# A change to a kernel

A Trainium2 kernel in Tile for eight cores. Each change is traced through the code before it is run; then its result is given, and at the end why.

## The inputs

From the reference program:

~~~python
D_MODEL = 1024
BATCH = 1
SEQ = 256
DEPTH = 1
CHUNK = 64
N_META = 16
Q_BLOCK = 128
HEAD_DIM = 64
N_HEADS_FOX = 8
N_HEADS_SB = 8
WIDTH_FOX = N_HEADS_FOX * HEAD_DIM
WIDTH_SB = N_HEADS_SB * HEAD_DIM
D_FF = 2816
CONV_WIDTH = 3
EPS = 1e-6
SPLIT_SIZES = (WIDTH_FOX, WIDTH_FOX, WIDTH_FOX, N_HEADS_FOX,
               WIDTH_SB, WIDTH_SB, WIDTH_SB, D_MODEL, D_MODEL)
PROJ_WIDTH = sum(SPLIT_SIZES)
SPLIT_POINTS = tuple(sum(SPLIT_SIZES[:i + 1]) for i in range(len(SPLIT_SIZES) - 1))
PLE_DIM = 256
N_DIFF_HEADS = 8
DIFF_HEAD_DIM = 64
DIFF_V_DIM = 2 * DIFF_HEAD_DIM
N_RET_HEADS = 4
RET_KEY_DIM = 128
RET_VAL_DIM = 2 * RET_KEY_DIM
D_FF_2 = 4 * D_MODEL
RET_CHUNK = 128
DIFF_QK_W = N_DIFF_HEADS * 2 * DIFF_HEAD_DIM
DIFF_V_W = N_DIFF_HEADS * DIFF_V_DIM
RET_QK_W = N_RET_HEADS * RET_KEY_DIM
RET_V_W = N_RET_HEADS * RET_VAL_DIM
D_IN = sum(IN_SPLITS)
_drawn_inputs = setup_float32
def setup_float32(seed=0):
    out = dict(first_inputs(seed))
    for name, value in second_inputs(seed + 1).items():
        if name != "x":
            out[name + "_2"] = value
    return out
def setup_float32(seed=0):
    import zlib
    import numpy as np
    out = dict(_drawn_inputs(seed))
    spreads = {}
    factors = {'conv_b': 3.039,
     'g_mix_2': 5.298,
     'lam_q1_2': 200.0,
     'lam_k1_2': 5.993,
     'lam_q2_2': 40.84,
     'lam_k2_2': 23.877,
     'g_diff_sub_2': 190.3,
     'g_ret_sub_2': 37.996,
     'g_mlp_2': 13.837,
     'g_ple_2': 200.0,
     'w_ple_gate_2': 31.568,
     'p_2': 8.0,
     'w_ple_2': 8.0}
    for name, (base, spread) in spreads.items():
        noise = np.random.default_rng([zlib.crc32(name.encode()), seed]).standard_normal(out[name].shape)
        drawn = base * np.exp(spread * noise) if base else spread * noise
        out[name] = __import__('jax').numpy.asarray(drawn.astype(out[name].dtype))
    for name, factor in factors.items():
        out[name] = (out[name] * factor).astype(out[name].dtype)
    return out
def setup_inputs():
    return {k: jnp.asarray(v).astype(jnp.bfloat16) for k, v in setup_float32(0).items()}
~~~

## The kernel

This version passes the check below. Parts that the changes do not touch are left out, as marked.

~~~python
import ml_dtypes
import numpy as np
import concourse.bass as bass
from concourse import mybir
F = mybir.dt.float32
H = mybir.dt.float16
B = mybir.dt.bfloat16
ACT = mybir.ActivationFunctionType
OP = mybir.AluOpType
AX = mybir.AxisListType
ALL = ("core_a", "core_b", "hbm")
GROUPS = [list(range(8))]
EPS = 1e-6
NEG = -1e30
NT = 272
NQ = 258
Q0 = 14
NS = 256
FF = 352
DEPTH = 4
GRP = ((0, 128), (128, 128), (256, 96))
KT = ((0, 128), (128, 128), (256, 16))
TMP = {"gq": 2, "e": 3, "sp": 3, "a": 3, "g": 2, "ta": 1, "tb": 1, "u": 3, "tp": 1, "tq": 1, "ge": 2, "sq": 3, "sqr": 1, "sqh": 2, "us2": 1, "t_": 2, "pe": 3, "pTs": 3,
       "relu": 2, "ot": 2, "st": 2, "dg": 3, "hp": 4, "r": 2, "hgx": 3, "hgh": 6, "h": 2, "m": 2, "stg": 2, "w2": 1, "wff": 1, "w1": 1, "tt": 2, "rs": 2, "rg": 2, "new": 2}
def input_shard_spec():
    return {
        "w_o_fox": (None, None, ALL),
        "w_o_sb": (None, None, ALL),
        "w_down": (None, ALL, None),
        "w_branch_diff_2": (None, None, ALL),
        "w_branch_ret_2": (None, None, ALL),
        "w_ff1_2": (None, None, ALL),
        "w_ff2_2": (None, ALL, None),
    }
# ... lines 35 to 61 left out
def kernel(tc, ins, outs):
    nc = tc.nc
    V, S, G, T, DMA = nc.vector, nc.scalar, nc.gpsimd, nc.tensor, nc.sync
# ... lines 65 to 72 left out
    with tc.sbuf_pool(name="sb", bufs=1) as P, tc.psum_pool(name="ps", bufs=8) as PS, \
            tc.manual_schedule(engines={mybir.EngineType.PE, mybir.EngineType.Activation, mybir.EngineType.DVE, mybir.EngineType.SP, mybir.EngineType.Pool}):
        uid = [0]
        def sb(shape, dt, name=None, **kw):
            uid[0] += 1
            tag = "hgx" if name in ("o1g", "mg", "payg", "junk", "hgt") else "hgh" if name in ("hga", "part", "rec") else "w2" if name == "wpg" else "wff" if name in ("fing", "wout") else "w1" if name == "wout2" else name
            if tag in TMP:
                kw = dict(tag=tag, bufs=TMP[tag])
            return P.tile(shape, dt, name=f"{name or 't'}_{uid[0]}", **kw)
        def ps(dt=F):
            uid[0] += 1
            return PS.tile([128, 512 if dt == F else 1024], dt, name=f"ps_{uid[0]}", tag="ps")
        mark = sb([1, 1], F, 'mark')
        sent = []
        def exchange(items):
            with tc.collective(replica_groups=GROUPS, shared_outs=[d for d, _, _, _ in items], sems=len(items)) as cc:
                incs = []
                for sem, (d, s, kind, pat) in zip(cc.sems, items):
                    incs.append(cc.remote_dma_broadcast_einops(d, s, remote_sem=sem, sizes={"j": 8} if "j" in pat else None, **{kind: pat}))
                src = items[-1][1]
                sent[:] = [G.tensor_copy(mark[0:1, 0:1], src[0:1, 0:1, 0] if len(src.shape) == 3 else src[0:1, 0:1])]
                for sem, inc, (d, s, kind, pat) in zip(cc.sems, incs, items):
                    cc.wait_inc(sem, inc, acquire=[d])
        SLOT = "R p f -> S p R f"
        PERM = "R (a j) f -> S (R a) j f"
        A2A = "R p S f -> S p R f"
        SROW = "R p f -> S (R p) f"
        chain = []
        held = []
        def hold(x_):
            held.append(x_)
        def bulk(out_, in_):
            d = DMA.dma_start(out=out_, in_=in_)
            after = [x_.ins.name for x_ in held] + ([chain[-DEPTH].ins.name] if len(chain) >= DEPTH else [])
            for nm in after:
                tc.add_manual_dep(d.ins, nm, mybir.DependencyInfo(mybir.DependencyClass.Sync, mybir.DependencyReason.DATA), reason="load window")
            held.clear()
            chain.append(d)
# ... lines 111 to 120 left out
        S.dma_start(out=xt[16:128, 0, :], in_=x[0, 0:112, :])
        S.dma_start(out=cit[:], in_=ci_t[:, :])
        S.dma_start(out=xt[:, 1, :], in_=x[0, 112:240, :])
# ... lines 124 to 126 left out
        S.dma_start(out=rows0[:], in_=ng[0, 0, :].rearrange("(k p) -> k p", p=128))
# ... lines 128 to 137 left out
        for i, base in enumerate((3080, 4104)):
            DMA.dma_start(out=w1[:, :, 385 + i * 128:513 + i * 128], in_=win[:, :, ds(pid * 128 + base, 128)])
        idb, sbm, fxm = cit[:, 0:128], cbt[:, 0:128], cbt[:, 128:288]
        idh, utri, ucum = cht[:, 0:128], cht[:, 128:256], cht[:, 256:528]
        bf_own = sb([1, 1], B, "bf")
# ... lines 143 to 167 left out
        V.memset(ones_b[:], 1.0)
        def warm(n):
            if n:
                w_ = ps()
                for _ in range(n):
                    T.matmul(w_[:, 0:512], ones_b[:, 0:128], ones_b[:], start=True, stop=True)
        warm(8)
        S.preload_act_table_set("natural_log_exp_and_others")
        epsc = sb([128, 1], F, "epsc")
        V.memset(epsc[:], EPS)
        r0t = sb([128, 3], F, "r0t")
        V.memset(r0t[:], 1.0)
# ... lines 180 to 182 left out
        V.memset(ones_h[:], 1.0)
        mean_b = sb([128, 128], B, "mean_b")
        V.memset(mean_b[:], 1.0 / 1024)
        neg_h = sb([128, 128], H, "neg_h")
        V.memset(neg_h[:], -1.0)
# ... lines 188 to 194 left out
        ssq = sb([128, 1], F, "ssq")
        S.activation(junk[:], xt[:, 0, :], ACT.Square, accum_out=r0t[:, 0:1])
        S.activation(junk[:, 0:128], xq[:], ACT.Square, accum_out=ssq[:])
        V.scalar_tensor_tensor(junk2[:], xt[:, 1, :], 1.0, xt[:, 1, :], OP.mult, OP.mult, accum_out=r0t[:, 1:2])
        pr = ps(B)
        pts = [ps(B) for _ in range(7)]
        g0 = sb([128, 8], F, "g0")
        def xpose(t, ks):
            o, n = KT[t]
            for k in ks:
                T.transpose(pts[k][:, o:o + n], xt[0:n, t, k * 128:(k + 1) * 128], idb[0:n, 0:n])
        xpose(0, range(7))
        T.transpose(pr[:, 0:8], rows0[:], idb[0:8, 0:8])
        V.tensor_copy(g0[:], pr[:, 0:8])
        xpose(1, range(7))
# ... lines 210 to 213 left out
        def gain(k):
            if k in (1, 3, 7):
                S.activation(hg[:, k, :], pts[k][:, 0:NT], ACT.Copy, scale=g0[:, k:k + 1])
            else:
                V.tensor_scalar(hg[:, k, :], pts[k][:, 0:NT], g0[:, k:k + 1], None, OP.mult)
# ... lines 219 to 221 left out
        T.matmul(psq[0:16, 0:1], sel[:], ssq[:], start=True, stop=True)
        S.activation(r0t[:, 0:2], r0t[:, 0:2], ACT.Ln, scale=1.0 / 1024, bias=epsc[:, 0:1])
        S.activation(r0t[0:16, 2:3], psq[0:16, 0:1], ACT.Ln, scale=1.0 / 1024, bias=epsc[0:16, 0:1])
        S.activation(r0t[:], r0t[:], ACT.Exp, scale=-0.5)
        dgs = []
        for t, (o, n) in enumerate(KT):
            dg = sb([128, 128], H, "dg")
            V.tensor_scalar(dg[0:n, 0:n], idb[0:n, 0:n], r0t[0:n, t:t + 1], None, OP.mult)
            dgs.append(dg)
        def proj(dst, w, c0, n, rhs, lo, hi):
            for k in range(8):
                T.matmul(dst[0:n, 0:hi - lo], w[:, k, c0:c0 + n], rhs[:, k, lo:hi], start=k == 0, stop=k == 7)
# ... lines 234 to 236 left out
        def kproj(ks):
            for k in ks:
                T.matmul(pk[:, 0:NT], w1[:, k, 128:256], hg[:, k, :], start=k == 0, stop=k == 7)
# ... lines 240 to 258 left out
        for t, (o, n) in enumerate(KT):
            V.scalar_tensor_tensor(fcol[0:n, t:t + 1], pvs[0:n, t * 129 + 128:t * 129 + 129], r0t[0:n, t:t + 1], bff[0:n, :], OP.mult, OP.add)
        V.tensor_scalar(v1[:, 0, :], pvs[:, 0:128], r0t[:, 0:1], None, OP.mult)
        V.tensor_scalar(v1[:, 1, :], pvs[:, 129:257], r0t[:, 1:2], None, OP.mult)
        zr = ((0, 0, 128, Q0), (1, 115, 128, 1), (2, 243, 16, 1))
        zps = []
        for t, q0, n, m0 in zr:
# ... lines 266 to 268 left out
            T.matmul(z[0:n, 0:w], k1[64:128, t * 128:t * 128 + n], q1[64:128, q0:NQ], start=True, stop=False)
            T.matmul(z[0:n, 0:mw], idb[0:n, 0:n], sbm[0:n, m0:m0 + mw], start=False, stop=True)
            zps.append(z)
        fs = []
        for i in range(3):
            L = (128, 256, 272)[i]
            s_ = ps()
            T.matmul(s_[0:86, 0:L], q1[0:64, i * 86:(i + 1) * 86], k1[0:64, 0:L], start=True, stop=False, skip_group_check=True)
            c0 = Q0 + 86 * i
            T.matmul(s_[0:86, c0:L], idb[0:86, 0:86], fxm[0:86, 0:L - c0], start=False, stop=False, skip_group_check=True)
            fs.append(s_)
        es = [sb([128, NQ], F, "e") for _ in zr]
        fa = sb([128, 3], F, "fa")
        lfb = sb([128, 3, 86], H, "lfb")
        def zop(i, fn, src, **kw):
            t, q0, n, m0 = zr[i]
            S.activation(es[i][0:n, 0:NQ - q0], src[i][0:n, 0:NQ - q0], fn, **kw)
        zop(0, ACT.Abs, zps)
        S.activation(fa[:], fcol[:], ACT.Abs)
        zop(1, ACT.Abs, zps)
        S.activation(fa[:], fa[:], ACT.Exp, scale=-1.0)
        zop(2, ACT.Abs, zps)
        S.activation(fa[:], fa[:], ACT.Ln, bias=1.0)
        for fn, kw in ((ACT.Exp, dict(scale=-1.0)), (ACT.Ln, dict(bias=1.0))):
            for i in range(3):
                zop(i, fn, es, **kw)
        V.scalar_tensor_tensor(lfb[:], fcol[:, :, None].broadcast_to([128, 3, 86]), 0.0, fa[:, :, None].broadcast_to([128, 3, 86]), OP.min, OP.subtract)
        for i in range(3):
            L = (128, 256, 272)[i]
# ... lines 298 to 302 left out
        def softplus(i):
            t, q0, n, m0 = zr[i]
            sps[i] = sb([128, NQ], H, "sp")
            V.scalar_tensor_tensor(sps[i][0:n, 0:NQ - q0], zps[i][0:n, 0:NQ - q0], 0.0, es[i][0:n, 0:NQ - q0], OP.max, OP.add)
        def rowmax(i):
            L = (128, 256, 272)[i]
            mx = sb([128, 1], F, f"mx{i}")
            V.tensor_reduce(mx[0:86, :], fs[i][0:86, 0:L], AX.X, OP.max, negate=True)
            mxs.append(mx)
        rowmax(0)
# ... lines 313 to 320 left out
        def gproj(i, ks):
            for k in ks:
                T.matmul(pgs[i][:, 0:NQ], w1[:, k, 385 + i * 128:513 + i * 128], hg[:, k, Q0:NT], start=k == 0, stop=k == 7)
# ... lines 324 to 330 left out
        for i in range(3):
            L = (128, 256, 272)[i]
            pe = sb([128, NT], H, "pe")
            sm = sb([128, 1], F, f"sm{i}")
            S.activation(pe[0:86, 0:L], fs[i][0:86, 0:L], ACT.Exp, bias=mxs[i][0:86, 0:1], accum_out=sm[0:86, 0:1])
            pes.append(pe)
            sms.append(sm)
        av = [None] * 3
        for t, q0, n, m0 in reversed(zr):
            a = sb([128, NQ], H, "a")
            S.activation(a[0:n, 0:NQ - q0], zps[t][0:n, 0:NQ - q0], ACT.Exp)
            av[t] = a
        dgh = []
        def normed(i):
            dg = sb([128, 128], H, f"dgh{i}")
            V.tensor_scalar(dg[0:86, 0:86], idb[0:86, 0:86], sms[i][0:86, 0:1], None, OP.mult)
            dgh.append(dg)
        V.reciprocal(sms[0][0:86, :], sms[0][0:86, :])
        normed(0)
        V.reciprocal(sms[1][0:86, :], sms[1][0:86, :])
        V.tensor_scalar(v1[0:16, 2, :], pvs[0:16, 258:386], r0t[0:16, 2:3], None, OP.mult)
        normed(1)
        V.reciprocal(sms[2][0:86, :], sms[2][0:86, :])
        normed(2)
        pT = [ps(), ps(), ps()]
# ... lines 356 to 375 left out
        def load_up(ps_):
            for kk, h in ps_:
                bulk(wup[:, kk * 4:kk * 4 + 4, h, :], wu[:, kk * 4:kk * 4 + 4, ds(pid * FF + h * 2816, FF)])
        o1g = sb([128, 8, NQ], H, "o1g")
        exchange([(o1g[:], o1[:], "repeat", SLOT)])
        hold(sent[0])
        for kk in (3, 4, 5, 6, 7):
            bulk(wout[:, kk, :], wout_src[:, kk, :])
        def sigmoids(pss, r, n):
# ... lines 385 to 389 left out
            gg, uu = g[:, 0:c, 0:n], u_[:, 0:c, 0:n]
            V.tensor_scalar(gg, gg, -40.0, None, OP.max)
            S.activation(uu, gg, ACT.Exp, scale=-1.0)
            S.activation(uu, uu, ACT.Ln, bias=1.0)
            o_ = sb([128, c, n], F, "sg")
            S.activation(o_[:], uu, ACT.Exp, scale=-1.0)
            return [o_[:, i, :] for i in range(c)]
        pgs = [p_[:, 0:NQ] for p_ in pgs]
        sg = sigmoids(pgs, r0[:, Q0:NT], NQ)
        T.transpose(pr2[:, 0:58], rows[:], idb[0:58, 0:58])
        gc = sb([128, 58], F, "gc")
        V.tensor_copy(gc[:], pr2[:, 0:58])
        gdiff, gret = gc[:, 56:57], gc[:, 57:58]
        gpost = sb([128, 2, 8], F, "gpost")
        V.tensor_tensor(gpost[:, 0, :], gc[:, 0:8], gc[:, 8:16], OP.mult)
        V.tensor_tensor(gpost[:, 1, :], gc[:, 16:24], gc[:, 24:32], OP.mult)
        def perch(g, w=32):
            return g[:, 0:8, None].broadcast_to([128, 8, w])
        gdiff2 = sb([128, 1], F, "gdiff2")
        V.tensor_scalar(gdiff2[:], gdiff, 1.0 - (0.8 - 0.6), None, OP.mult)
        pc = ps(B)
        for h in range(2):
            for g, (o, n) in enumerate(GRP):
                T.transpose(pc[0:n, (h * 3 + g) * 4:(h * 3 + g) * 4 + 4], crow[0:4, h, o:o + n], idb[0:4, 0:4])
        cc_ = sb([128, 24], F, "cc")
        for h in range(2):
# ... lines 416 to 419 left out
        for k in range(8):
            T.transpose(po[:, k * 34:(k + 1) * 34], xs[:, k * 128:(k + 1) * 128], idb[0:34, 0:34])
        S.copy(h0.rearrange("p a f -> p (a f)"), po[:, 0:272])
        h0m = sb([128, 8, 34], F, "h0m")
        warm(4)
        py = [ps(), ps()]
        for i in range(2):
            for r in range(8):
                T.matmul(py[i][:, 0:NQ], wo[i * 64:(i + 1) * 64, r, :], o1g[i * 64:(i + 1) * 64, r, :], start=r == 0, stop=r == 7)
        def gated(n, py, sg, late=1):
# ... lines 430 to 434 left out
            m = sb([128, 8, w], H, "m")
            V.tensor_tensor(m[:, :, 0:32], ta[:, o2:n].rearrange("p (s f) -> p s f", s=8), tb[:, o2:n].rearrange("p (s f) -> p s f", s=8), OP.add)
            if o2:
                V.tensor_tensor(m[:, :, 32:w], ta[:, None, 0:o2].broadcast_to([128, 8, o2]), tb[:, None, 0:o2].broadcast_to([128, 8, o2]), OP.add)
            mg = sb([128, 8, w], H, f"mg{w}")
            exchange([(mg[:], m[:], "rearrange", A2A)])
            warm(6)
            return mg
        def mix(mg, wt, w):
            ph = [ps(), ps()]
            for mm in range(8):
                for k in range(8):
                    T.matmul(ph[mm // 4][:, (mm % 4) * w:(mm % 4 + 1) * w], wt[:, k, mm * 128:(mm + 1) * 128], mg[:, k, :], start=k == 0, stop=k == 7)
            return [p_[:, 0:4 * w] for p_ in ph]
        m1g = gated(NQ, py, sg)
        hold(sent[0])
        load_up(wup_p)
        wdn = sb([128, 3, 1024], B, "wdn")
        w2 = sb([128, 8, 1280], B, "w2")
        win2 = ins["w_in_2"][0].rearrange("(k p) c -> p k c", p=128)
        hp = pid // 2
        offs = (pid * 128, pid * 128 + 1024, hp * 128 + 3072, hp * 128 + 3584, pid * 128 + 5120,
                pid * 128 + 6144, pid * 128 + 7168, pid * 128 + 2048, hp * 256 + 4096)
        def load_w2(idx):
            for i in idx:
                w_ = 256 if i == 8 else 128
                for kk in range(2):
                    bulk(w2[:, kk * 4:kk * 4 + 4, i * 128:i * 128 + w_], win2[:, kk * 4:kk * 4 + 4, ds(offs[i], w_)])
        taps = sb([128, 4, 3, 128], B, "taps")
        for h in range(2):
            for g, (o, n) in list(enumerate(GRP))[2 - 2 * h:]:
                for j in range(3):
                    i_ = (h * 3 + g) * 4 + j
                    if j == 2:
                        S.activation(taps[0:n, h + g if h else 0, j, 0:n], idb[0:n, 0:n], ACT.Copy, scale=cc_[0:n, i_:i_ + 1])
                    else:
                        V.tensor_scalar(taps[0:n, h + g if h else 0, j, 0:n], idb[0:n, 0:n], cc_[0:n, i_:i_ + 1], None, OP.mult)
        V.tensor_tensor(h0m[:], h0[:], perch(gc[:, 8:16], 34), OP.mult)
        def tok(t):
            return t.rearrange("p a f -> p (a f)")
        def pertok(r, w=32, a=8):
            return r[:, None, :].broadcast_to([128, a, w])
        def c4(p_):
            return p_.rearrange("p (a f) -> p a f", a=4)
        HALF = (slice(0, 4), slice(4, 8))
        def rms(srcs, w=32):
            sq = sb([128, 8 * w], B, "sq")
            p_ = ps()
            for i, src in enumerate(srcs):
                S.activation(sq[:, i * 4 * w:(i + 1) * 4 * w], src, ACT.Square)
                for k in range(4 * i, 4 * i + 4):
                    T.matmul(p_[:, 0:w], mean_b[:], sq[:, k * w:(k + 1) * w], start=k == 0, stop=k == 7)
            r = sb([128, w], F, "rs")
            def fin_():
                S.activation(r[:], p_[:, 0:w], ACT.Ln, bias=epsc[:, 0:1])
                S.activation(r[:], r[:], ACT.Exp, scale=-0.5)
                return r
            return fin_
        def flat(t):
            return [tok(t[:, h_]) for h_ in HALF]
        def spread(hps, r, w):
            hs = [sb([128, 8, 4, w], H, "hga") for _ in range(2)]
            rg = sb([128, 8, w], F, "rg")
            exchange([(h_.rearrange("p r a f -> p r (a f)"), tok(hp), "repeat", SLOT) for h_, hp in zip(hs, hps)] + [(rg[:], r[:], "repeat", SLOT)])
            return (lambda k: hs[k // 4][:, :, k % 4, :]), hs, rg
        def sandwich(pms, w, g, gm, hold, holdm):
            warm(2)
            rf_ = rms(pms, w)
            ta, tb = sb([128, 8, w], F, "tt"), sb([128, 8, w], F, "tt")
            for pm, h_ in zip(pms, HALF):
                V.tensor_tensor(tb[:, h_], c4(pm), perch(gm, w)[:, h_], OP.mult)
                V.tensor_tensor(ta[:, h_], c4(pm), perch(g, w)[:, h_], OP.mult)
            r = rf_()
            hps = [sb([128, 4, w], H, "hp") for _ in range(2)]
            for h_ in HALF:
                V.tensor_tensor(tb[:, h_], tb[:, h_], pertok(r, w, 4), OP.mult)
            for hp, h_ in zip(hps, HALF):
                V.tensor_tensor(hp[:], tb[:, h_], holdm[:, h_], OP.add)
            new = sb([128, 8, w], F, "new")
            for h_ in HALF:
                V.tensor_tensor(ta[:, h_], ta[:, h_], pertok(r, w, 4), OP.mult)
            for h_ in HALF:
                V.tensor_tensor(new[:, h_], ta[:, h_], hold[:, h_], OP.add)
            warm(6)
            rn = rms(flat(new), w)()
            return (new,) + spread(hps, rn, w)
        h1, hg2, _, r2 = sandwich(mix(m1g, wout, 34), 34, gc[:, 0:8], gpost[:, 0, :], h0[:], h0m[:])
        hold(sent[0])
        warm(1)
        for kk in range(2):
            bulk(wdn[:, kk, :], ins["w_down"][0, kk * 128:kk * 128 + 128, :])
        bulk(wdn[0:96, 2, :], ins["w_down"][0, 256:352, :])
        load_w2((0, 1, 3))
        altab = sb([128, 386], B, "altab")
        bulk(altab[:], al_t[ds(pid, 1)].rearrange("a p c -> (a p) c"))
        load_w2((4, 2, 7))
        lt = sb([1, 2, 64], F, "lt")
        V.tensor_tensor(lt[:], lamr[:, 0::2, :], lamr[:, 1::2, :], OP.mult)
        ls = sb([1, 2], F, "ls")
        V.tensor_reduce(ls[:], lt[:], AX.X, OP.add)
        S.activation(ls[:], ls[:], ACT.Exp)
        lm = sb([1, 4], F, "lm")
        V.tensor_tensor(lm[:, 3:4], ls[:, 1:2], ls[:, 0:1], OP.subtract)
        V.tensor_scalar(lm[:, 3:4], lm[:, 3:4], -(0.8 - 0.6), None, OP.add)
        V.scalar_tensor_tensor(lm[:, 0:1], lm[:, 3:4], -1.0, lm[:, 3:4], OP.mult, OP.max)
        V.tensor_scalar(lm[:, 0:1], lm[:, 0:1], 1.0, None, OP.max)
        V.reciprocal(lm[:, 0:1], lm[:, 0:1])
        V.tensor_tensor(lm[:, 1:2], lm[:, 3:4], lm[:, 0:1], OP.mult)
        V.tensor_scalar(lm[:, 2:3], lm[:, 0:1], lm[:, 0:1], EPS, OP.mult, OP.mult)
        h1m = sb([128, 8, 32], F, "h1m")
        V.tensor_tensor(h1m[:], h1[:, :, 0:32], perch(gc[:, 24:32]), OP.mult)
        def down_part(pds, w, hidt, i, n, last):
            for s_ in range(8):
                T.matmul(pds[s_ // 2][:, (s_ % 2) * NS:(s_ % 2 + 1) * NS], w[0:n, i, s_ * 128:(s_ + 1) * 128], hidt[0:n, i, :], start=i == 0 and s_ % 2 == 0, stop=last, skip_group_check=True)
        last_p = []
        def down_sum(pds, dt, ident):
            parts = [sb([128, 8, 4, 32], dt, "part") for _ in range(2)]
            recs = [sb([128, 8, 128], dt, "rec") for _ in range(2)]
            for j, pd in enumerate(pds):
                dst = parts[j // 2][:, :, (j % 2) * 2:(j % 2) * 2 + 2, :].rearrange("p s a f -> p a s f")
                src = pd[:, 0:512].rearrange("p (a s f) -> p a s f", a=2, s=8)
                if j % 2:
                    last_p[:] = [S.copy(dst, src)]
                else:
                    V.tensor_copy(dst, src)
            exchange([(rec[:], part.rearrange("p s a f -> p s (a f)"), "rearrange", A2A) for rec, part in zip(recs, parts)])
            warm(6)
            ph = [ps(), ps()]
            for h in range(2):
                for r in range(8):
                    T.matmul(ph[h][:, 0:128], ident, recs[h][:, r, :], start=r == 0, stop=r == 7)
            return [p_[:, 0:128] for p_ in ph]
        wup2 = wup.rearrange("p k h c -> p k (h c)")
        hid = sb([128, 3, NS], H, "hid")
        order = [(g, h) for g in range(3) for h in range(2)]
        us, pcvs = {}, {}
        def conv_early(g, h):
            if g < 2 and h == 0:
                tp = sb([128, NS], F, "tp")
                c_ = cc_[:, (h * 3 + g) * 4:(h * 3 + g) * 4 + 4]
                tq = sb([128, NS], F, "tq")
                S.activation(tq[:], us[g, h][:, 0:NS], ACT.Copy, scale=c_[:, 0:1])
                G.tensor_scalar(tp[:], us[g, h][:, 1:1 + NS], c_[:, 1:2], None, OP.mult)
                G.tensor_tensor(tp[:], tp[:], tq[:], OP.add)
                pcvs[g, h] = tp
        def conv(g, h):
            n = GRP[g][1]
            if g < 2 and h == 0:
                pcv = pcvs[g, h]
                i_ = (h * 3 + g) * 4 + 2
                V.scalar_tensor_tensor(pcv[:], us[g, h][:, 2:2 + NS], cc_[:, i_:i_ + 1], pcv[:], OP.mult, OP.add)
            else:
                pcv = ps()
                for j in range(3):
                    T.matmul(pcv[0:n, 0:NS], taps[0:n, h + g if h else 0, j, 0:n], us[g, h][0:n, j:j + NS], start=j == 0, stop=j == 2)
                pcvs[g, h] = pcv
            if h == 1:
                ge = sb([128, NS], F, "ge")
                S.activation(ge[0:n, :], pcvs[g, 0][0:n, 0:NS], ACT.Gelu_apprx_tanh, bias=cc_[0:n, g * 4 + 3:g * 4 + 4])
                V.scalar_tensor_tensor(hid[0:n, g, :], pcv[0:n, 0:NS], cc_[0:n, (3 + g) * 4 + 3:(3 + g) * 4 + 4], ge[0:n, :], OP.add, OP.mult)
        S.preload_act_table_set("gelu_apprx_tanh_and_others")
        for i, (g, h) in enumerate(order):
            o, n = GRP[g]
            pu = ps()
            for k in range(8):
                T.matmul(pu[0:n, 0:272], wup2[:, k, h * FF + o:h * FF + o + n], hg2(k), start=k == 0, stop=k == 7)
            u = sb([128, NQ], H, "u")
            pv_ = pu[0:n, 0:272].rearrange("p (r f) -> p r f", r=8)
            V.tensor_tensor(u[0:n, 2:NQ].rearrange("p (r f) -> p r f", r=8), pv_[:, :, 0:32], r2[0:n, :, 0:32], OP.mult)
            V.tensor_tensor(u[0:n, 0:2], pv_[:, 0, 32:34], r2[0:n, 0, 32:34], OP.mult)
            us[g, h] = u
            if i == 5:
                pds = [ps() for _ in range(4)]
                down_part(pds, wdn, hid, 0, 128, False)
            if i:
                conv(*order[i - 1])
            conv_early(g, h)
        conv(*order[-1])
        S.preload_act_table_set("natural_log_exp_and_others")
        down_part(pds, wdn, hid, 1, 128, False)
        down_part(pds, wdn, hid, 2, 96, True)
        pffn = down_sum(pds, H, idh)
        hold(sent[0])
        load_w2((8,))
        detab = sb([128, 384], F, "detab")
        bulk(detab[:], de_t[ds(pid, 1)].rearrange("a p c -> (a p) c"))
        load_w2((5,))
        x1, hg3, hg3h, r3a = sandwich(pffn, 32, gc[:, 16:24], gpost[:, 1, :], h1[:, :, 0:32], h1m[:])
        r3 = tok(r3a)
        hold(sent[0])
        load_w2((6,))
        cload = {}
        for nm in ("w_branch_diff_2", "w_branch_ret_2"):
            cload[nm] = sb([128, 8, 128], B, nm)
            bulk(cload[nm][:], ins[nm][0].rearrange("(p j) c -> p j c", j=8))
        wpl = sb([128, 2, 1024], B, "wpl")
        bulk(wpl[:], ins["w_ple_2"][0].rearrange("(k p) c -> p k c", p=128))
        pt = sb([32, 256], B, "pt")
        bulk(pt[:], ins["p_2"][0, 0][ds(pid * 32, 32), :])
        wout2 = sb([128, 8, 1024], B, "wout2")
        wout2_src = ins["w_out_2"][0].rearrange("(k p) c -> p k c", p=128)
        for kk in range(8):
            bulk(wout2[:, kk, :], wout2_src[:, kk, :])
        wff = sb([128, 2, 4096], B, "wff")
        wf1 = wff[:, 0, :].rearrange("p (k c) -> p k c", k=8)
        wf1_src = ins["w_ff1_2"][0].rearrange("(k p) c -> p k c", p=128)
        wf2 = wff[:, 1, :].rearrange("p (k c) -> p k c", k=4)
        wf2_src = ins["w_ff2_2"][0].rearrange("(k p) c -> p k c", p=128)
        pl = ps()
        T.matmul(pl[:, 0:3], ones_f[0:1, :], lm[:, 0:3], start=True, stop=True)
        gretm = sb([128, 2], F, "gretm")
        V.tensor_scalar(gretm[:], altab[:, 384:386], gret, None, OP.mult)
        lamc = sb([128, 3], F, "lamc")
        V.tensor_copy(lamc[:], pl[:, 0:3])
        warm(1)
        def proj2(i):
            p_ = ps()
            for k in range(8):
                T.matmul(p_[:, 0:NS], w2[:, k, i * 128:(i + 1) * 128], hg3(k), start=k == 0, stop=k == 7)
            return p_
        qk2 = sb([128, 4, NS], H, "qk2")
        va2 = sb([128, 2, 128], B, "va2")
        vr2 = sb([128, 2, 256], H, "vr2")
        hgt = sb([128, 8, NS], H, "hgt")
        for t in range(2):
            for i in range(2):
                G.tensor_copy(hgt[:, i * 4:i * 4 + 4, t * 128:(t + 1) * 128].rearrange("p k (r f) -> p r k f", r=4), hg3h[i][:, t * 4:t * 4 + 4])
        r3t = sb([128, 2], F, "r3t")
        junk3 = sb([128, 128], F, "junk3")
        for t in range(2):
            V.scalar_tensor_tensor(junk3[:], idb, 1.0, r3[:, t * 128:(t + 1) * 128], OP.mult, OP.mult, accum_out=r3t[:, t:t + 1])
        def vproj(p_, t, c0, n, ks=range(8)):
            for k in ks:
                T.matmul(p_, hgt[:, k, t * 128:(t + 1) * 128], w2[:, k, c0:c0 + n], start=k == 0, stop=k == 7)
        pqa, pka = proj2(0), proj2(1)
        V.scalar_tensor_tensor(qk2[:, 0, :], pqa[:, 0:NS], 0.125, r3, OP.mult, OP.mult)
        V.tensor_tensor(qk2[:, 1, :], pka[:, 0:NS], r3, OP.mult)
        pva = ps()
        for t in range(2):
            vproj(pva[:, t * 128:(t + 1) * 128], t, 896, 128)
        for t in range(2):
            S.activation(va2[:, t, :], pva[:, t * 128:(t + 1) * 128], ACT.Copy, scale=r3t[:, t:t + 1])
        aT = sb([128, 2, NS], B, "aT")
        mx = sb([128, 4], F, "mx2")
        sm = sb([128, 4], F, "sm2")
        pe2 = sb([128, 4, 256], H, "pe2")
        for i in range(2):
            L = 128 * (i + 1)
            sc = []
            for c in range(2):
                s_ = ps()
                T.matmul(s_[:, 0:L], qk2[c * 64:(c + 1) * 64, 0, i * 128:(i + 1) * 128], qk2[c * 64:(c + 1) * 64, 1, 0:L], start=True, stop=False)
                sc.append(s_)
            for c in range(2):
                T.matmul(sc[c][:, 0:L], idb, altab[:, 128 * i:128 * i + L], start=False, stop=True)
            for c in range(2):
                b = 2 * i + c
                V.tensor_reduce(mx[:, b:b + 1], sc[c][:, 0:L], AX.X, OP.max, negate=True)
                S.activation(pe2[:, b, 0:L], sc[c][:, 0:L], ACT.Exp, bias=mx[:, b:b + 1], accum_out=sm[:, b:b + 1])
        pqr = proj2(2)
        V.tensor_tensor(qk2[:, 2, :], pqr[:, 0:NS], r3, OP.mult)
        pkr = proj2(3)
        dg0 = sb([128, 2, 128], B, "dg0")
        dg1 = sb([128, 2, 128], B, "dg1")
        for i in range(2):
            V.reciprocal(sm[:, 2 * i:2 * i + 2], sm[:, 2 * i:2 * i + 2])
            V.tensor_scalar(dg0[:, i, :], idb, sm[:, 2 * i:2 * i + 1], lamc[:, 0:1], OP.mult, OP.mult)
            V.tensor_scalar(dg1[:, i, :], idb, sm[:, 2 * i + 1:2 * i + 2], lamc[:, 1:2], OP.mult, OP.mult)
            if i == 0:
                V.tensor_tensor(qk2[:, 3, :], pkr[:, 0:NS], r3, OP.mult)
# ... lines 705 to 707 left out
        grc = sb([128, NS], F, "grc")
        V.tensor_scalar(grc[:], gr_[:], -40.0, None, OP.max)
        pa = ps()
        for j, (i, t) in enumerate(((0, 0), (1, 0), (1, 1))):
# ... lines 712 to 716 left out
        T.matmul(prs[:, 256:384], qk2[:, 3, 128:256], qk2[:, 2, 128:256], start=True, stop=True)
        S.activation(grc[:], grc[:], ACT.Exp, scale=-1.0)
        sT = sb([128, 384], H, "sT")
        V.tensor_tensor(sT[:], prs[:, 0:384], detab[:], OP.mult)
# ... lines 721 to 725 left out
        sqa = sb([128, NS], B, "sqr")
        S.activation(sqa[:], pya[:, 0:NS], ACT.Square)
        S.activation(grc[:], grc[:], ACT.Ln, bias=1.0)
        S.activation(grc[:], grc[:], ACT.Exp, scale=-1.0)
        V.tensor_scalar(vr2[:, 0, :], pv0[:, 0:256], r3t[:, 0:1], None, OP.mult)
        vproj(pv1[:, 0:256], 1, 1024, 256, range(4))
        T.matmul(pst[:, 0:NS], ones_b[:, 0:128], sqa[:], start=True, stop=True)
        vproj(pv1[:, 0:256], 1, 1024, 256, range(4, 8))
        ry = sb([128, NS], F, "ry")
        S.activation(ry[:], pst[:, 0:NS], ACT.Ln, scale=1.0 / 128, bias=lamc[:, 2:3])
        V.tensor_tensor(gr_[:], gr_[:], grc[:], OP.mult)
        pay = sb([128, 2, NS], H, "pay")
# ... lines 738 to 742 left out
        def half_mm(t):
            for h in range(2):
                o_ = pyr[t][:, h * 128:(h + 1) * 128]
                for j in range(t + 1):
                    T.matmul(o_, vr2[:, j, h * 128:(h + 1) * 128], sT[:, (t + j) * 128:(t + j + 1) * 128], start=j == 0, stop=j == t)
        def half_sq(t):
            sq_ = sqh[t]
            for h in range(2):
                T.matmul(prq[:, t * 128:(t + 1) * 128], ones_b[:, 0:128], sq_[:, h, :], start=h == 0, stop=h == 1)
        sqh = [sb([128, 2, 128], B, "sqh") for _ in range(2)]
        hs_ = [slice(0, 128), slice(128, 256)]
        def u_a(t):
            V.tensor_scalar(us2[:, hs_[t]], pyr[t][:, 0:128], gretm[:, 0:1], None, OP.mult)
        def u_b(t):
            V.scalar_tensor_tensor(us2[:, hs_[t]], pyr[t][:, 128:256], gretm[:, 1:2], us2[:, hs_[t]], OP.mult, OP.add)
        def u_c(t):
            V.tensor_tensor(us2[:, hs_[t]], us2[:, hs_[t]], gr_[:, hs_[t]], OP.mult)
        def square(t):
            S.activation(sqh[t].rearrange("p a b -> p (a b)"), pyr[t][:, 0:256], ACT.Square)
        half_mm(0)
        V.tensor_scalar(vr2[:, 1, :], pv1[:, 0:256], r3t[:, 1:2], None, OP.mult)
        S.activation(ry[:], ry[:], ACT.Exp, scale=-0.5)
        square(0)
        pgs = [proj2(5)[:, 0:NS]]
# ... lines 767 to 773 left out
        def g_ev(i):
            V.tensor_tensor(gqa[:, i, 0:NS], pgs[i], r3, OP.mult)
        def g_cl(i):
            V.tensor_scalar(gqa[:, i, 0:NS], gqa[:, i, 0:NS], -40.0, None, OP.max)
        def g_act(i):
            S.activation(gqu[:, i, 0:NS], gqa[:, i, 0:NS], ACT.Exp, scale=-1.0)
            S.activation(gqu[:, i, 0:NS], gqu[:, i, 0:NS], ACT.Ln, bias=1.0)
            S.activation(sg_[:, i, :], gqu[:, i, 0:NS], ACT.Exp, scale=-1.0)
        g_ev(0)
        half_sq(0)
# ... lines 784 to 788 left out
        def gproj2(ks):
            for k in ks:
                T.matmul(pg1[:, 0:NS], w2[:, k, 768:896], hg3(k), start=k == 0, stop=k == 7)
        gproj2(range(4))
        half_sq(1)
        gproj2(range(4, 8))
        pgs.append(pg1[:, 0:NS])
        u_b(1)
        u_c(1)
        S.activation(rr[:], prq[:, 0:NS], ACT.Ln, scale=1.0 / 256, bias=epsc[:, 0:1])
        S.activation(rr[:], rr[:], ACT.Exp, scale=-0.5)
        g_act(0)
        pT2 = sb([128, 2, 32], B, "pT2")
        p_ = ps(B)
        for k in range(2):
            T.transpose(p_[:, k * 32:(k + 1) * 32], pt[:, k * 128:(k + 1) * 128], idb[0:32, 0:32])
        V.tensor_copy(pT2.rearrange("p a b -> p (a b)"), p_[:, 0:64])
        V.tensor_tensor(pay[:, 1, :], rr[:], us2[:], OP.mult)
        exchange([(payg[i][:], pay[:, i, :], "repeat", PERM) for i in range(2)])
        hold(sent[0])
        for kk in range(3):
            bulk(wf1[:, kk * 2:kk * 2 + 2, :], wf1_src[:, kk * 2:kk * 2 + 2, :])
        g_ev(1)
        g_cl(1)
        g_act(1)
        sg2 = [sg_[:, i, :] for i in range(2)]
        py = [ps(), ps()]
        def branch(i, nm):
            for r in range(8):
                T.matmul(py[i][:, 0:NS], cload[nm][:, r, :], payg[i][:, r, :], start=r == 0, stop=r == 7)
        warm(2)
        branch(0, "w_branch_diff_2")
        ppl = ps()
        for m in range(8):
            for k in range(2):
                T.matmul(ppl[:, m * 32:(m + 1) * 32], wpl[:, k, m * 128:(m + 1) * 128], pT2[:, k, :], start=k == 0, stop=k == 1)
        ple = sb([128, 8, 32], F, "ple")
        V.tensor_copy(tok(ple), ppl[:, 0:NS])
        warm(1)
        branch(1, "w_branch_ret_2")
        m2g = gated(NS, py, sg2, 1)
        hold(sent[0])
        for kk in range(3, 4):
            bulk(wf1[:, kk * 2:kk * 2 + 2, :], wf1_src[:, kk * 2:kk * 2 + 2, :])
        for kk in range(2):
            bulk(wf2[:, kk, :], wf2_src[:, kk, :])
        pm2 = mix(m2g, wout2, 32)
        x2 = sb([128, 8, 32], F, "x2")
        hps = [sb([128, 4, 32], H, "hp") for _ in range(2)]
        for pm, h_ in zip(pm2, HALF):
            V.tensor_tensor(x2[:, h_], c4(pm), x1[:, h_], OP.add)
        for hp, h_ in zip(hps, HALF):
            V.tensor_tensor(hp[:], x2[:, h_], perch(gc[:, 32:40])[:, h_], OP.mult)
        warm(2)
        hg4, _, r4a = spread(hps, rms(flat(x2))(), 32)
        r4 = tok(r4a)
        hold(sent[0])
        for kk in range(2, 4):
            bulk(wf2[:, kk, :], wf2_src[:, kk, :])
        warm(4)
        hid2 = sb([128, 4, NS], B, "hid2")
        for g in range(4):
            pu = ps()
            for k in range(8):
                mm_ = T.matmul(pu[:, 0:NS], wf1[:, k, g * 128:(g + 1) * 128], hg4(k), start=k == 0, stop=k == 7)
            if g == 0:
                gate_ins = mm_
            t_ = sb([128, NS], F, "relu")
            V.scalar_tensor_tensor(t_[:], pu[:, 0:NS], 0.0, r4, OP.max, OP.mult)
            S.activation(hid2[:, g, :], t_[:], ACT.Square)
        pds = [ps() for _ in range(4)]
        for g in range(4):
            down_part(pds, wf2, hid2, g, 128, g == 3)
        wpg = sb([128, 8, 1280], B, "wpg")
        wpg_src = ins["w_ple_gate_2"][0].rearrange("(k p) c -> p k c", p=128)
        for kk in range(8):
            d = DMA.dma_start(out=wpg[:, kk, 0:1024], in_=wpg_src[:, kk, :])
            tc.add_manual_dep(d.ins, gate_ins.ins.name, mybir.DependencyInfo(mybir.DependencyClass.Sync, mybir.DependencyReason.DATA), reason="load window")
        pffn2 = down_sum(pds, B, idb)
        x3 = sb([128, 8, 32], F, "x3")
        x3g = sb([128, 8, 32], B, "x3g")
        for pm, h_ in zip(pffn2, HALF):
            V.tensor_tensor(x3[:, h_], c4(pm), x2[:, h_], OP.add)
            V.tensor_tensor(x3g[:, h_], x3[:, h_], perch(gc[:, 40:48])[:, h_], OP.mult)
        pgt = [ps(), ps()]
        def gate_mm(m, k):
            T.matmul(pgt[m // 4][:, (m % 4) * 32:(m % 4 + 1) * 32], wpg[:, k, m * 128:(m + 1) * 128], x3g[:, k, :], start=k == 0 and m % 4 == 0, stop=k == 7, skip_group_check=True)
        for k in range(3):
            for m in range(8):
                gate_mm(m, k)
        r5f = rms(flat(x3))
        for m in range(8):
            for k in range(3, 8):
                gate_mm(m, k)
        r5 = r5f()
        S.preload_act_table_set("sigmoid_and_others")
        gp = sb([128, 8, 32], F, "gp")
        x4 = sb([128, 8, 32], F, "x4")
        x4s = sb([128, 8, 32], B, "x4s")
        x4g = sb([128, 8, 32], B, "x4g")
        for i, h_ in enumerate(HALF):
            V.tensor_tensor(gp[:, h_], c4(pgt[i][:, 0:128]), pertok(r5, 32, 4), OP.mult)
        for h_ in HALF:
            S.activation(gp[:, h_], gp[:, h_], ACT.Sigmoid)
            V.tensor_tensor(gp[:, h_], gp[:, h_], ple[:, h_], OP.mult)
        S.preload_act_table_set("natural_log_exp_and_others")
        for h_ in HALF:
            V.tensor_tensor(x4[:, h_], gp[:, h_], x3[:, h_], OP.add)
        for h_ in HALF:
            V.tensor_tensor(x4s[:, h_], x4[:, h_], x4[:, h_], OP.mult)
        for h_ in HALF:
            V.tensor_tensor(x4g[:, h_], x4[:, h_], perch(gc[:, 48:56])[:, h_], OP.mult)
        warm(6)
        pfs = ps()
        pfo = [ps(B), ps(B)]
        for k in range(8):
            T.matmul(pfs[0:32, 0:1], x4s[:, k, :], mean_b[:, 0:1], start=k == 0, stop=k == 7)
        for k in range(8):
            T.transpose(pfo[k // 4][0:32, (k % 4) * 128:(k % 4 + 1) * 128], x4g[:, k, :], idb)
        rf = sb([32, 1], F, "rf")
        S.activation(rf[:], pfs[0:32, 0:1], ACT.Ln, bias=epsc[0:32, 0:1])
        S.activation(rf[:], rf[:], ACT.Exp, scale=-0.5)
        fin = sb([32, 2, 512], B, "fin")
        V.tensor_scalar(fin[:, 0, :], pfo[0][0:32, 0:512], rf[:, 0:1], None, OP.mult)
        S.activation(fin[:, 1, :], pfo[1][0:32, 0:512], ACT.Copy, scale=rf[:, 0:1])
        fing = sb([32, 2, 8, 512], B, "fing")
        exchange([(fing[:, i], fin[:, i, :], "repeat", SLOT) for i in range(2)])
        o_v = out[0].rearrange("(r p) c -> p r c", p=32)
        for i, e in enumerate((DMA, S)):
            e.dma_start(out=o_v[:, :, i * 512:(i + 1) * 512], in_=fing[:, i])
~~~

## The check

Each version is built for the chip and then run in the instruction-level simulator with its race detector on. The run must end, and the outputs must be finite and agree with the reference within bounds. A version can fail by a data race, a semaphore race, a deadlock, NaN or inf, wrong values, a read of memory that it has not written, or a refusal by the build. The simulator fills memory that was never written with NaN and refuses most reads of bytes that still belong to an earlier tile. Tile gives a tile its slot at its first write; tiles of one tag take their slots in the order in which the code first writes them, while other ready work may be reordered; a deadlock over slots is found when the kernel is built. The race detector takes semaphore waits and drains, with what follows from them, as order. Queue order serves between TensorE's matmuls and transposes, except in the row-tile case below; on another engine it does not order a compute instruction's write after an earlier compute instruction's read, whatever the distance. It also counts as data races, when nothing orders them, two engines on one PSUM bank and 32-partition quadrant, reads included; two matmuls from different row tiles of one tiling mode into one bank and quadrant; and two Pool instructions in which different Q7 cores both read or both write the same 16 partitions, the cores being counted from each operand's start partition. A wait on an engine's compute instruction covers its earlier compute instructions. Most reads of SBUF or PSUM bytes last written under another tensor's name are refused, padding included.

## Change 1, to the kernel above

~~~diff
--- before.py
+++ after.py
@@ -533,16 +533,6 @@
         ls = sb([1, 2], F, "ls")
         V.tensor_reduce(ls[:], lt[:], AX.X, OP.add)
         S.activation(ls[:], ls[:], ACT.Exp)
-        lm = sb([1, 4], F, "lm")
-        V.tensor_tensor(lm[:, 3:4], ls[:, 1:2], ls[:, 0:1], OP.subtract)
-        V.tensor_scalar(lm[:, 3:4], lm[:, 3:4], -(0.8 - 0.6), None, OP.add)
-        V.scalar_tensor_tensor(lm[:, 0:1], lm[:, 3:4], -1.0, lm[:, 3:4], OP.mult, OP.max)
-        V.tensor_scalar(lm[:, 0:1], lm[:, 0:1], 1.0, None, OP.max)
-        V.reciprocal(lm[:, 0:1], lm[:, 0:1])
-        V.tensor_tensor(lm[:, 1:2], lm[:, 3:4], lm[:, 0:1], OP.mult)
-        V.tensor_scalar(lm[:, 2:3], lm[:, 0:1], lm[:, 0:1], EPS, OP.mult, OP.mult)
-        h1m = sb([128, 8, 32], F, "h1m")
-        V.tensor_tensor(h1m[:], h1[:, :, 0:32], perch(gc[:, 24:32]), OP.mult)
         def down_part(pds, w, hidt, i, n, last):
             for s_ in range(8):
                 T.matmul(pds[s_ // 2][:, (s_ % 2) * NS:(s_ % 2 + 1) * NS], w[0:n, i, s_ * 128:(s_ + 1) * 128], hidt[0:n, i, :], start=i == 0 and s_ % 2 == 0, stop=last, skip_group_check=True)
@@ -564,6 +554,17 @@
                 for r in range(8):
                     T.matmul(ph[h][:, 0:128], ident, recs[h][:, r, :], start=r == 0, stop=r == 7)
             return [p_[:, 0:128] for p_ in ph]
+        lm = sb([1, 4], F, "lm")
+        h1m = sb([128, 8, 32], F, "h1m")
+        def lam_late():
+            V.tensor_tensor(lm[:, 3:4], ls[:, 1:2], ls[:, 0:1], OP.subtract)
+            V.tensor_scalar(lm[:, 3:4], lm[:, 3:4], -(0.8 - 0.6), None, OP.add)
+            V.scalar_tensor_tensor(lm[:, 0:1], lm[:, 3:4], -1.0, lm[:, 3:4], OP.mult, OP.max)
+            V.tensor_scalar(lm[:, 0:1], lm[:, 0:1], 1.0, None, OP.max)
+            V.reciprocal(lm[:, 0:1], lm[:, 0:1])
+            V.tensor_tensor(lm[:, 1:2], lm[:, 3:4], lm[:, 0:1], OP.mult)
+            V.tensor_scalar(lm[:, 2:3], lm[:, 0:1], lm[:, 0:1], EPS, OP.mult, OP.mult)
+            V.tensor_tensor(h1m[:], h1[:, :, 0:32], perch(gc[:, 24:32]), OP.mult)
         wup2 = wup.rearrange("p k h c -> p k (h c)")
         hid = sb([128, 3, NS], H, "hid")
         order = [(g, h) for g in range(3) for h in range(2)]
@@ -609,6 +610,8 @@
             if i:
                 conv(*order[i - 1])
             conv_early(g, h)
+            if i == 3:
+                lam_late()
         conv(*order[-1])
         S.preload_act_table_set("natural_log_exp_and_others")
         down_part(pds, wdn, hid, 1, 128, False)
@@ -881,38 +884,40 @@
             for k in range(3, 8):
                 gate_mm(m, k)
         r5 = r5f()
-        S.preload_act_table_set("sigmoid_and_others")
-        gp = sb([128, 8, 32], F, "gp")
-        x4 = sb([128, 8, 32], F, "x4")
-        x4s = sb([128, 8, 32], B, "x4s")
-        x4g = sb([128, 8, 32], B, "x4g")
+        gp = [sb([128, 4, 32], F, "gp") for _ in range(2)]
+        gu = [sb([128, 4, 32], F, "gu") for _ in range(2)]
+        x4 = [sb([128, 4, 32], F, "x4") for _ in range(2)]
+        x4s = [sb([128, 4, 32], B, "x4s") for _ in range(2)]
+        x4g = [sb([128, 4, 32], B, "x4g") for _ in range(2)]
+        for i in range(2):
+            V.tensor_tensor(gp[i][:], c4(pgt[i][:, 0:128]), pertok(r5, 32, 4), OP.mult)
+            V.tensor_scalar(gp[i][:], gp[i][:], -40.0, None, OP.max)
+        for i in range(2):
+            S.activation(gu[i][:], gp[i][:], ACT.Exp, scale=-1.0)
+            S.activation(gu[i][:], gu[i][:], ACT.Ln, bias=1.0)
+            S.activation(gp[i][:], gu[i][:], ACT.Exp, scale=-1.0)
         for i, h_ in enumerate(HALF):
-            V.tensor_tensor(gp[:, h_], c4(pgt[i][:, 0:128]), pertok(r5, 32, 4), OP.mult)
-        for h_ in HALF:
-            S.activation(gp[:, h_], gp[:, h_], ACT.Sigmoid)
-            V.tensor_tensor(gp[:, h_], gp[:, h_], ple[:, h_], OP.mult)
-        S.preload_act_table_set("natural_log_exp_and_others")
-        for h_ in HALF:
-            V.tensor_tensor(x4[:, h_], gp[:, h_], x3[:, h_], OP.add)
-        for h_ in HALF:
-            V.tensor_tensor(x4s[:, h_], x4[:, h_], x4[:, h_], OP.mult)
-        for h_ in HALF:
-            V.tensor_tensor(x4g[:, h_], x4[:, h_], perch(gc[:, 48:56])[:, h_], OP.mult)
-        warm(6)
+            V.tensor_tensor(gp[i][:], gp[i][:], ple[:, h_], OP.mult)
+            V.tensor_tensor(x4[i][:], gp[i][:], x3[:, h_], OP.add)
+            S.activation(x4s[i][:], x4[i][:], ACT.Square)
+            V.tensor_tensor(x4g[i][:], x4[i][:], perch(gc[:, 48:56])[:, h_], OP.mult)
+        warm(4)
         pfs = ps()
         pfo = [ps(B), ps(B)]
-        for k in range(8):
-            T.matmul(pfs[0:32, 0:1], x4s[:, k, :], mean_b[:, 0:1], start=k == 0, stop=k == 7)
-        for k in range(8):
-            T.transpose(pfo[k // 4][0:32, (k % 4) * 128:(k % 4 + 1) * 128], x4g[:, k, :], idb)
+        for i in range(2):
+            for k in range(4):
+                T.matmul(pfs[0:32, 0:1], x4s[i][:, k, :], mean_b[:, 0:1], start=i + k == 0, stop=i == 1 and k == 3)
+            for k in range(4):
+                T.transpose(pfo[i][0:32, k * 128:(k + 1) * 128], x4g[i][:, k, :], idb)
         rf = sb([32, 1], F, "rf")
         S.activation(rf[:], pfs[0:32, 0:1], ACT.Ln, bias=epsc[0:32, 0:1])
         S.activation(rf[:], rf[:], ACT.Exp, scale=-0.5)
-        fin = sb([32, 2, 512], B, "fin")
-        V.tensor_scalar(fin[:, 0, :], pfo[0][0:32, 0:512], rf[:, 0:1], None, OP.mult)
-        S.activation(fin[:, 1, :], pfo[1][0:32, 0:512], ACT.Copy, scale=rf[:, 0:1])
+        fin = [sb([32, 512], B, "fin") for _ in range(2)]
         fing = sb([32, 2, 8, 512], B, "fing")
-        exchange([(fing[:, i], fin[:, i, :], "repeat", SLOT) for i in range(2)])
+        for i in range(2):
+            V.tensor_scalar(fin[i][:, 0:288], pfo[i][0:32, 0:288], rf[:, 0:1], None, OP.mult)
+            S.activation(fin[i][:, 288:512], pfo[i][0:32, 288:512], ACT.Copy, scale=rf[:, 0:1])
+        exchange([(fing[:, i], fin[i][:], "repeat", SLOT) for i in range(2)])
         o_v = out[0].rearrange("(r p) c -> p r c", p=32)
         for i, e in enumerate((DMA, S)):
             e.dma_start(out=o_v[:, :, i * 512:(i + 1) * 512], in_=fing[:, i])
~~~

### Trace

1. The hunks in the diff's order:
- Hunk 1 removes the `lm` and `h1m` tiles and their eight VectorE instructions from before `down_part`. The `lt`, `ls` and `ACT.Exp` lines stay.
- Hunk 2 creates `lm` [1,4] and `h1m` [128,8,32] after `down_sum`, and wraps the same eight instructions in `lam_late()`.
- Hunk 3 calls `lam_late()` in the up-projection loop when `i == 3`.
- Hunk 4a drops two table preloads. It makes `gp`, `x4`, `x4s` and `x4g` pairs of [128,4,32] tiles, adds the pair `gu`, and replaces Sigmoid by clamp, Exp, Ln, Exp.
- Hunk 4b moves the square to ScalarE, cuts `warm(6)` to `warm(4)`, and interleaves the `pfs` matmuls with the `pfo` transposes.
- Hunk 4c makes `fin` two [32,512] tiles and splits each `pfo[i]` at column 288 between VectorE and ScalarE. The last exchange sends `fin[i][:]`.

2. `lam_late` and its readers. The loop has six trips, `order` = (0,0),(0,1),(1,0),(1,1),(2,0),(2,1). Trip 0 makes `u` and calls `conv_early`. Trip 3 runs `conv(*order[2])`, then `conv_early(1,1)`, which does nothing because h is 1, then `lam_late()` once. Trip 5 makes `pds`. Is `lm` or `h1m` read before that? `h1m` is first read in the second `sandwich` through `holdm[:, h_]`, after the loop and `down_sum`. `lm` is first read by `T.matmul(pl[:, 0:3], ones_f[0:1, :], lm[:, 0:3]...)`, later still. All of `lm[:, 0:3]` is written: column 0 by the max and reciprocal, column 1 by the product, column 2 by the EPS line. The writes precede both reads in program order.

3. Inputs of `lam_late`. `ls` is written by the reduce and by `S.activation(ls[:], ls[:], ACT.Exp)`, which remains ahead of the gelu preload on ScalarE. `h1` is the first tile of tag `new`, which has two slots; the second goes to `x1`. Is `h1` overwritten before the call? No third `new` tile is made, and `h1[:, :, 0:32]` is read again in the second sandwich anyway. The names the closure captures are not reassigned in the printed lines before trip 3.

4. Can the call cause a wait cycle? VectorE at trip 3 waits for an Exp issued on ScalarE before the loop, and for its own earlier results. No ScalarE, TensorE or Pool work before that Exp needs anything from trip 3. Each `lm` step after the first reads an earlier step's output on VectorE, where the Trainium skill's Vector engine page says a same-engine read-after-write needs a semaphore; Tile tracks those accesses and emits the waits, as it did when the lines stood earlier. No cycle arises.

5. New tiles and tags. `gp`, `gu`, `x4`, `x4s`, `x4g` and `fin` are absent from `TMP`, so `sb` passes no tag. Do two tiles of one name share a slot with bufs=1? The name carries `uid`, so `gp_n` and `gp_n+1` differ. If an untagged tile took its tag from the call line, every untagged tile of this kernel would share `return P.tile(...)`, which contradicts long-lived pairs such as `h0m` and `gc`. So each is its own tile. Bytes per partition: `gp` 1024 as before, `x4` 1024, `x4s` 512, `x4g` 512, `fin` 2048, all unchanged; `gu` adds 1024. The total cannot be formed from the printed lines, and the growth is small.

6. The sigmoid. `gp[i]` is written from `c4(pgt[i][:, 0:128])` [128,4,32], one PSUM input, times `pertok(r5, 32, 4)`, same shape. Can Exp overflow, given gains of 200 and 31.568? The clamp at -40 bounds exp(-g) by e^40, about 2.4e17. Ln(1 + that) is about 40, and Exp(-40) about 4e-18. For large positive g, exp(-g) is 0, Ln(1) is 0 and the result is 1. This equals 1/(1+exp(-g)) apart from a negligible floor below -40.

7. Tables. The last preload left is `natural_log_exp_and_others` after the convolutions, and that set has Exp and Ln. Square and Copy already run under it in `rms` and `va2`. No Sigmoid remains in the printed code, so no other set is wanted.

8. Second half, i = 0 then 1: `gp[i]` times `ple[:, h_]`, plus `x3[:, h_]`, Square to bf16, then `x4g`. Every tile is written whole before it is read, under its own name. ScalarE overwrites `gp[i]` after VectorE wrote it, and VectorE reads it back; both are tracked tile dependencies.

9. The `pfs` group. `start=i + k == 0` is true only at i=0,k=0; `stop` only at i=1,k=3. Eight matmuls accumulate. Between them, four transposes write `pfo[0]`. Can a transpose disturb the group? The Trainium skill's PSUM page says that a 2-byte transpose clears its own bank's bits; `pfo[0]` is another `ps` tile, one 2 KiB bank, so `pfs` keeps its bits. Transposes at k*128 write even aligned runs of 128 bf16 elements.

10. PSUM slots. From `pgt` on: two, `rms` one, `warm` one, `pfs` one, `pfo` two, seven in all with eight slots. Their first-write order is the old one. The preceding `ph` tiles of `down_sum` are read into `x3` before any of this is needed. Nothing holds a slot in a cycle.

11. The split of `pfo[i]`. VectorE reads `pfo[i][0:32, 0:288]` and ScalarE reads `pfo[i][0:32, 288:512]`: same bank, same quadrant, no data dependence. Formerly the two engines read different banks. Is that an unordered collision? The Trainium skill's PSUM page counts reads against reads as colliding. Tile, however, serializes any same-bank pair of two engines within a tensor. `sandwich` shows the same kind of pair in print: `S.activation(sq[...], src, ACT.Square)` and `V.tensor_tensor(tb[:, h_], c4(pm), ...)` both read `pm`, with no data edge, and that is within the checked version. So the pair costs time but is ordered.

12. Coverage and sending of `fin`. Columns 0–287 and 288–511 make 512, on 32 partitions. `fin[i][:]` is [32,512], the shape of the old `fin[:, i, :]`, into `fing[:, i]` [32,8,512]. Does the send wait for both writers? `down_sum` already sends `parts`, each written by VectorE and ScalarE, through the same `exchange`. The `mark` copy reads element (0,0) of `fin[1]`, now written by VectorE; it is a 2-D source, so the right branch is taken, and no `hold` follows. The semaphore count remains two for two items.

13. Weighing. Nothing fails in the printed lines. The riskiest new access is the two-engine read of each `pfo[i]` bank, closed by Tile's same-bank ordering as `sandwich` already relies on. Smaller risks are the extra 1 KiB and the Sigmoid replacement, whose clamp line keeps it finite. The forecast is a pass.

Verdict before the run: it passes the check (chance of passing: 91 in 100).

### Result

The version passed the check.

## Why change 1 passed

A near version deadlocked:

~~~text
concourse.bass_interp.DeadlockException: Deadlock detected!
Tile fing_324_1706 (needed by I-1711, InstRemoteDMABroadcastHostgenTriggerAnt from kernel.py::88) is waiting for a slot of tag 'wff' of pool 'sb' (bufs=1); all of that tag's slots are held by fing_323_1705.
If the tiles on a line above must be live at the same time, raise bufs= for their tag or give some of them another tag.
Core 0, ins I-1712, InstRegisterAlu from kernel.py::88 deadlocked waiting for instruction I-1711, InstRemoteDMABroadcastHostgenTriggerAnt from kernel.py::88 to start in instruction I-1712
[cut]
~~~

From that version to this one:

~~~diff
--- before.py
+++ after.py
@@ -914,10 +914,10 @@
         S.activation(rf[:], rf[:], ACT.Exp, scale=-0.5)
         fin = [sb([32, 512], B, "fin") for _ in range(2)]
-        fing = [sb([32, 8, 512], B, "fing") for _ in range(2)]
+        fing = sb([32, 2, 8, 512], B, "fing")
         for i in range(2):
             V.tensor_scalar(fin[i][:, 0:288], pfo[i][0:32, 0:288], rf[:, 0:1], None, OP.mult)
             S.activation(fin[i][:, 288:512], pfo[i][0:32, 288:512], ACT.Copy, scale=rf[:, 0:1])
-        exchange([(fg[:], f_[:], "repeat", SLOT) for fg, f_ in zip(fing, fin)])
+        exchange([(fing[:, i], fin[i][:], "repeat", SLOT) for i in range(2)])
         o_v = out[0].rearrange("(r p) c -> p r c", p=32)
         for i, e in enumerate((DMA, S)):
-            e.dma_start(out=o_v[:, :, i * 512:(i + 1) * 512], in_=fing[i][:])
+            e.dma_start(out=o_v[:, :, i * 512:(i + 1) * 512], in_=fing[:, i])
~~~

The easiest place to break is the landing buffer of the last exchange. In `sb`, the code gives `"fing"` and `"wout"` the tag `wff`, and `TMP` sets `"wff": 1`, so `wout`, `wff` and `fing` share one slot in turn.

The line that keeps it right is `fing = sb([32, 2, 8, 512], B, "fing")`. It is one tile of 2*8*512*2 = 16384 bytes per partition, as large as `wff` (2*4096*2). Both items land in `fing[:, i]`, so the collective needs one slot. The slot's last user before it, `wff`, is read for the last time by `down_part(pds, wf2, hid2, ...)`.

The near version made `fing = [sb([32, 8, 512], B, "fing") for _ in range(2)]`: two tiles on that one slot. The message says `fing_324_1706` waits for tag `wff` (bufs=1), held by `fing_323_1705`. The first tile is released only after its output DMA has read it, and the code places that DMA after `exchange`, which needs the second tile. The rule is in the code (`TMP`) and the message. Tile finds it while building, so no program reaches a chip.

The split `fin` pair is safe because `fin` has no entry in `TMP`. The two engines' reads of one `pfo[i]` bank are ordered by Tile's same-bank tracking.

The trace in hindsight. The forecast was right. Step 5 did the decisive kind of check: it looked up the new pairs in `TMP` and found that "`gp`, `gu`, `x4`, `x4s`, `x4g` and `fin` are absent from `TMP`". It did not take up `fing`, which `sb` puts on `wff` with one slot. Step 12 used `fing[:, i]` for shape only, so the trace never named the line that the near version broke. The pass settles, in the check, the doubts of step 11 (two engines on one `pfo[i]` bank), step 5 (the extra 1024 bytes of `gu`) and step 6 (the sigmoid's values). Step 5's claim that untagged tiles are separate was inferred from other tiles, and step 5 left the space total open because some lines are not printed.

To carry over. When a change splits a tile into a pair, follow each name through `sb` to its tag and slot count: two tiles that one exchange needs together cannot come from a tag with bufs=1.
